# A change to a kernel

A Trainium2 kernel in Tile for eight cores. Each change is traced through the code before it is run; then its result is given, and at the end why.

## The inputs

From the reference program:

~~~python
D_MODEL = 2048
BATCH = 1
SEQ = 256
DEPTH = 1
HEAD_DIM = D_MODEL // 16
FOX_HEADS = 6
SWA_HEADS = 6
SWA_KV_HEADS = 2
MEM_HEADS = 4
MEM_LEN = 256
WINDOW = 128
Q_BLOCK = 128
D_FF = 5632
EPS = 1e-6
NEG_INF = -1e30
FOX_W = FOX_HEADS * HEAD_DIM
SWA_Q_W = SWA_HEADS * HEAD_DIM
SWA_KV_W = SWA_KV_HEADS * HEAD_DIM
MEM_W = MEM_HEADS * HEAD_DIM
MIX_WIDTH = FOX_W + SWA_Q_W + MEM_W
IN_SPLITS = [FOX_W, FOX_W, FOX_W, FOX_HEADS, SWA_Q_W, SWA_KV_W, SWA_KV_W, MEM_W]
IN_WIDTH = int(sum(IN_SPLITS))
IN_CUTS = [int(c) for c in np.cumsum(IN_SPLITS)[:-1]]
kernel_name = "hybrid_fox_swa_memory_macaron"
_drawn_inputs = setup_float32
def setup_float32(seed: int = 0) -> dict:
    key = jax.random.key(0)
    ks = jax.random.split(key, 32)
    f32 = jnp.float32
    def w(k, shape, fan_in):
        return jax.random.normal(k, shape, f32) * (fan_in ** -0.5)
    def gain(k, shape):
        return 1.0 + 0.02 * jax.random.normal(k, shape, f32)
    L = DEPTH
    return {
        "x": jax.random.normal(ks[0], (BATCH, SEQ, D_MODEL), f32),
        "mem": jax.random.normal(ks[1], (BATCH, MEM_LEN, D_MODEL), f32),
        "ffn1_norm": gain(ks[2], (L, D_MODEL)),
        "ffn1_gate": w(ks[3], (L, D_MODEL, D_FF), D_MODEL),
        "ffn1_up": w(ks[4], (L, D_MODEL, D_FF), D_MODEL),
        "ffn1_down": w(ks[5], (L, D_FF, D_MODEL), D_FF),
        "mix_norm": gain(ks[6], (L, D_MODEL)),
        "mem_norm": gain(ks[7], (L, D_MODEL)),
        "w_in": w(ks[8], (L, D_MODEL, IN_WIDTH), D_MODEL),
        "forget_bias": jax.random.uniform(ks[9], (L, FOX_HEADS), f32, 1.0, 4.0),
        "w_mem_k": w(ks[10], (L, D_MODEL, MEM_W), D_MODEL),
        "w_mem_v": w(ks[11], (L, D_MODEL, MEM_W), D_MODEL),
        "fox_q_gain": gain(ks[12], (L, HEAD_DIM)),
        "fox_k_gain": gain(ks[13], (L, HEAD_DIM)),
        "swa_q_gain": gain(ks[14], (L, HEAD_DIM)),
        "swa_k_gain": gain(ks[15], (L, HEAD_DIM)),
        "swa_sinks": jax.random.normal(ks[16], (L, SWA_HEADS), f32),
        "mem_q_gain": gain(ks[17], (L, HEAD_DIM)),
        "mem_k_gain": gain(ks[18], (L, HEAD_DIM)),
        "w_out": w(ks[19], (L, MIX_WIDTH, D_MODEL), MIX_WIDTH),
        "ffn2_norm": gain(ks[20], (L, D_MODEL)),
        "ffn2_gate": w(ks[21], (L, D_MODEL, D_FF), D_MODEL),
        "ffn2_up": w(ks[22], (L, D_MODEL, D_FF), D_MODEL),
        "ffn2_down": w(ks[23], (L, D_FF, D_MODEL), D_FF),
    }
def setup_float32(seed=0):
    import zlib
    import numpy as np
    out = dict(_drawn_inputs(seed))
    spreads = {}
    factors = {'ffn1_norm': 6.214,
     'mix_norm': 6.513,
     'mem_norm': 8.0,
     'fox_q_gain': 8.0,
     'fox_k_gain': 8.0,
     'swa_q_gain': 8.0,
     'swa_k_gain': 8.0,
     'swa_sinks': 103.597,
     'mem_q_gain': 8.0,
     'mem_k_gain': 8.0,
     'ffn2_norm': 7.552}
    for name, (base, spread) in spreads.items():
        noise = np.random.default_rng([zlib.crc32(name.encode()), seed]).standard_normal(out[name].shape)
        drawn = base * np.exp(spread * noise) if base else spread * noise
        out[name] = __import__('jax').numpy.asarray(drawn.astype(out[name].dtype))
    for name, factor in factors.items():
        out[name] = (out[name] * factor).astype(out[name].dtype)
    return out
def setup_inputs():
    return {k: jnp.asarray(v).astype(jnp.bfloat16) for k, v in setup_float32(0).items()}
~~~

## The kernel

This version passes the check below. Parts that the changes do not touch are left out, as marked.

~~~python
import numpy as np
import ml_dtypes
from contextlib import ExitStack
from concourse import bass, mybir
AF = mybir.ActivationFunctionType
ALU = mybir.AluOpType
AX = mybir.AxisListType
f16 = mybir.dt.float16
bf16 = mybir.dt.bfloat16
f32 = mybir.dt.float32
G8 = [list(range(8))]
EPS = 1e-6
NEG = -1e30
AXES = ("core_a", "core_b", "hbm")
FC = 704
HS = 16.0
AHEAD = 760 * 1024
LNEXP = "natural_log_exp_and_others"
SILU = "silu_and_others"
def input_shard_spec():
    col = (None, None, AXES)
    return {
        "ffn1_gate": col, "ffn1_up": col, "ffn1_down": (None, AXES, None),
        "ffn2_gate": col, "ffn2_up": col, "ffn2_down": col,
        "w_out": col,
        "w_mem_k": (None, None, ("core_b", "hbm")),
        "w_mem_v": (None, None, ("core_b", "hbm")),
        "mem": (None, AXES, None),
        "mix_norm": (None, AXES),
        "ffn2_norm": (None, AXES),
    }
# ... lines 32 to 43 left out
TYPES = ("fq", "fk", "sq", "sk", "mq", "mk")
# ... lines 45 to 79 left out
def steps(pid, vals):
    e = vals[0]
    for c in range(1, 8):
        d = vals[c] - vals[c - 1]
        if d:
            e = (pid >= c) * d + e
    return e
def kernel(tc, ins, outs):
    nc = tc.nc
    out = outs[0]
    V, S, T, SY, PO = nc.vector, nc.scalar, nc.tensor, nc.sync, nc.gpsimd
# ... lines 91 to 103 left out
    with ExitStack() as es:
# ... lines 105 to 108 left out
        def bank(tag, shape, dt=f32, name=None):
            return pp.tile(shape, dt, tag=tag, name=name or tag)
        def t_(name, shape, dt=f32, tag=None):
            return sb.tile(shape, dt, tag=tag or name, name=name)
        loads = []
        def load(o, i, **kw):
            ld = SY.dma_start(out=o, in_=i, **kw)
            ahead = 0
            for prev, size in reversed(loads):
                ahead += size
                if ahead >= AHEAD + size:
                    tc.add_manual_dep(ld.ins, prev.ins.name, mybir.DependencyInfo(mybir.DependencyClass.Sync, mybir.DependencyReason.DATA), reason="load pacing")
                    break
            loads.append((ld, 2 * int(np.prod(o.shape))))
            return ld
        queue = []
        def pump(n, after):
            for i in range(n):
                if queue:
                    ld = queue.pop(0)()
                    if i == 0:
                        tc.add_manual_dep(ld.ins, after.ins.name, mybir.DependencyInfo(mybir.DependencyClass.Sync, mybir.DependencyReason.DATA), reason="loads behind the exchange")
        def rng(eng, e, lo, hi):
            return eng.snap(e).with_bounds(min_val=lo, max_val=hi) if not isinstance(e, int) else e
        def rstd_(o, i, n, bias=None):
            S.activation(o, i, AF.Ln, scale=1.0 / n, bias=bias if bias is not None else 0.0)
            S.activation(o, o, AF.Exp, scale=-0.5)
# ... lines 136 to 141 left out
        S.dma_start(out=grow1[:], in_=ins["ffn1_norm"][0].rearrange("(k p) -> k p", p=128))
        identb = t_("identb", [128, 128], bf16)
        S.dma_start(out=identb[:], in_=d_identb[:, :])
# ... lines 145 to 147 left out
        PO.dma_start(out=tab[:], in_=d_tab[bass.ds(pidp, 1), :, :].rearrange("c p n -> (c p) n"))
        ident32 = t_("ident32", [128, 128])
        PO.dma_start(out=ident32[:], in_=d_ident32[:, :])
        grow = t_("grow", [10, 128], bf16)
        PO.dma_start(out=grow[0:2], in_=ins["mix_norm"][0].rearrange("(k p) -> k p", p=128))
        PO.dma_start(out=grow[2:4], in_=ins["ffn2_norm"][0].rearrange("(k p) -> k p", p=128))
# ... lines 154 to 156 left out
        PO.dma_start(out=gmemb[:], in_=ins["mem_norm"][0].rearrange("(q p j) -> p q j", q=4, j=4))
        pos = t_("pos", [128, 2])
        PO.dma_start(out=pos[:], in_=d_pos[:, :])
        fbs = t_("fbs", [128, 12], bf16)
        PO.dma_start(out=fbs[:, 0:6], in_=ins["forget_bias"][0:1, :].to_broadcast([128, 6]))
        PO.dma_start(out=fbs[:, 6:12], in_=ins["swa_sinks"][0:1, :].to_broadcast([128, 6]))
        wgu, mix = {}, {}
        def load_x(tb, c0, c1):
            load(xs[tb][:, c0:c1], xv[:, tb, c0:c1])
        def gu_tiles(ffn, ci, ks):
            w = t_(f"wgu{ffn}_{ci}", [128, 4, 2 * FC], bf16, tag=f"wgu{ci}")
            mx = t_(f"wmx{ffn}_{ci}", [128, 4, 2, 64], bf16, tag=f"wmx{ci}")
            for n, k in enumerate(ks):
                wgu[ffn, k] = (w, n, mx)
            mix[ffn, ci] = (mx, w[:].rearrange("p k (a f) -> p k a f", a=2))
            return w
        def load_gu(ffn, ci, ks, hs=(0, 2)):
            w = wgu[ffn, ks[0]][0]
            for h in hs:
                for part, nm in enumerate(("gate", "up")):
                    src = ins[f"ffn{ffn}_{nm}"][0].rearrange("(k p) f -> p k f", p=128)
                    k0 = ks[h]
                    sl = src[:, k0:k0 + 2, :] if ks[1] - ks[0] == 1 else src[:, k0:k0 + 3:2, :]
                    load(w[:, h:h + 2, part * FC:(part + 1) * FC], sl)
        def mix_copy(ffn, ci, h):
            mx, wv_ = mix[ffn, ci]
            V.tensor_copy(mx[:, h:h + 2], wv_[:, h:h + 2, :, 640:704])
        CH1 = [[4 * c + i for i in range(4)] for c in range(4)]
        CH2 = [[0, 2, 4, 6], [8, 10, 12, 14], [1, 3, 5, 7], [9, 11, 13, 15]]
        for c in range(4):
            gu_tiles(1, c, CH1[c])
# ... lines 188 to 204 left out
        load(masks[:], d_mask[:, :].rearrange("p (a b) -> p a b", a=3))
        negut = t_("negut", [128, 2, 256], f16)
        load(negut[:], d_negu[:, :, :])
        xown = t_("xown", [128, 2, 256], bf16)
        load(xown[:], xv[:, :, bass.ds(pid * 256, 256)])
        w_in = ins["w_in"][0]
        wf = t_("wf", [128, 2, 6], bf16)
        load(wf[:], w_in[bass.ds(pid * 256, 256), 2304:2310].rearrange("(a p) f -> p a f", p=128))
        wd1 = []
        for dc in range(4):
            w = t_(f"wd1_{dc}", [128, 6, 512], bf16, tag=f"wd{dc}")
            cs = slice(dc * 512, dc * 512 + 512)
            load(w[:, 0:3, :], ins["ffn1_down"][0][0:384, cs].rearrange("(j p) d -> p j d", p=128))
            load(w[:, 3:5, :], ins["ffn1_down"][0][384:640, cs].rearrange("(j p) d -> p j d", p=128))
            load(w[0:64, 5, :], ins["ffn1_down"][0][640:704, cs])
            wd1.append(w)
        wi = w_in.rearrange("(k p) f -> p k f", p=128)
        wp = [t_(f"wp{b}", [128, 16, 256], bf16) for b in range(2)]
        for b, cols in enumerate((COL0, COL1)):
            off = rng(SY, steps(pid, cols), 0, 4102 - 256)
            for h in (0, 8):
                ld = lambda b=b, h=h, off=off: load(wp[b][:, h:h + 8, :], wi[:, h:h + 8, bass.ds(off, 256)])
                if b == 0:
                    ld()
                else:
                    queue.append(ld)
        wm = [t_(f"wm{n}", [128, 4, 4, 128], bf16) for n in range(2)]
        for n, nm in enumerate(("w_mem_k", "w_mem_v")):
            queue.append(lambda n=n, nm=nm: load(wm[n][:], ins[nm][0].rearrange("(q p j) f -> p q j f", q=4, j=4)))
        wo = t_("wo", [128, 16, 256], bf16)
        for h in (0, 8):
            queue.append(lambda h=h: load(wo[:, h:h + 8, :], ins["w_out"][0][128 * h:128 * h + 1024].rearrange("(k p) f -> p k f", p=128)))
        for c in range(4):
            gu_tiles(2, c, CH2[c])
        def late_loads():
            for c in range(4):
                ks = CH2[c]
                w = wgu[2, ks[0]][0]
                for h in (0, 2):
                    for part, nm in enumerate(("gate", "up")):
                        src = ins[f"ffn2_{nm}"][0].rearrange("(k p) f -> p k f", p=128)
                        queue.append(lambda w=w, h=h, part=part, src=src, k0=ks[h]: load(w[:, h:h + 2, part * FC:(part + 1) * FC], src[:, k0:k0 + 3:2, :]))
            src = ins["ffn2_down"][0].rearrange("(r f) d -> f r d", f=FC)
            w2 = [t_(f"wd2_{i}", [128, 12, 256], bf16, tag=f"wd{i}") for i in range(4)]
            n = 4
            slots = {(5, r): (0, r) for r in range(4)}
            for jj in range(5):
                for h in (0, 4):
                    i, o = divmod(n, 12)
                    queue.append(lambda i=i, o=o, jj=jj, h=h: load(w2[i][:, o:o + 4, :], src[128 * jj:128 * jj + 128, h:h + 4]))
                    for r in range(4):
                        slots[jj, h + r] = (i, o + r)
                    n += 4
            queue.append(lambda: load(w2[0][0:64, 0:4, :], src[640:704, 0:8:2]))
            queue.append(lambda: load(w2[0][64:128, 0:4, :], src[640:704, 1:8:2]))
            return lambda jj, r: w2[slots[jj, r][0]][:, slots[jj, r][1], :]
        onesb = t_("onesb", [128, 128], bf16)
        V.memset(onesb[:], 1.0)
        ones32 = t_("ones32", [128, 128])
        V.memset(ones32[:], 1.0)
        epst = t_("epst", [128, 1])
        V.memset(epst[:], EPS)
        mhalf = t_("mhalf", [128, 1])
        V.memset(mhalf[:], -0.5)
        sendq = [t_(f"sendq{h}", [128, 10, 128], f16) for h in range(2)]
        for h in range(2):
            PO.memset(sendq[h][:], 0.0)
        pw = bank("t0", [128, 128], f32, "pw")
        for i in range(34):
            T.matmul(pw[:], warm[:], warm[:], start=True, stop=True)
        ident16 = t_("ident16", [128, 128], f16)
        identr = t_("identr", [128, 128], bf16)
        PO.tensor_copy(ident16[:], identb[:])
        PO.tensor_scalar(identr[:], identb[:], 2.0 / HS, None, op0=ALU.mult)
        t18 = t_("t18", [128, 18])
# ... lines 280 to 284 left out
        def split16(dst, col, nm, E=PO):
            lo = t_(nm, [128, 1])
            E.tensor_scalar(dst[:, 0, :], ones32[:], col, None, op0=ALU.mult)
            E.tensor_tensor(lo[:], col, dst[:, 0, 0:1], op=ALU.subtract)
            E.tensor_scalar(dst[:, 1, :], ones32[:], lo[:], None, op0=ALU.mult)
        isq = t_("isq", [128, 2, 128], bf16)
        selc = t_("selc", [112, 128], bf16)
# ... lines 292 to 301 left out
        split16(lfs, tab[:, 40:41], "lfsw")
        S.preload_act_table_set(LNEXP)
        pg1 = bank("t1", [128, 16], bf16, "pg1")
        T.transpose(pg1[:], grow1[:], identb[0:16, 0:16])
        g1 = t_("g1", [128, 16])
# ... lines 307 to 309 left out
        def x_part(h, c):
            parts = ((0, 2, 0), (2, 4, 1)) if h == 0 and c == 0 else ((0, 4, 0),)
            for n, (a, b, act) in enumerate(parts):
                pt = bank(f"t{(n + c) % 2}", [128, b - a, 128], bf16, f"pt{h}{c}{a}")
                for i in range(a, b):
                    k = 4 * c + i
                    T.transpose(pt[:, i - a, :], xs[h][:, k * 128:(k + 1) * 128], identb[:])
                if act:
                    for i in range(a, b):
                        k = 4 * c + i
                        S.activation(xg1[h][:, k, :], pt[:, i - a, :], AF.Copy, scale=g1[:, k:k + 1])
                else:
                    ks = slice(4 * c + a, 4 * c + b)
                    V.tensor_tensor(xg1[h][:, ks, :], pt[:], g1[:, ks].unsqueeze(2).to_broadcast([128, b - a, 128]), op=ALU.mult)
        def x_square(h):
            for c in range(2):
                jk = t_(f"junk{h}{c}", [128, 1024], bf16, tag="mn")
                S.activation(jk[:], xs[h][:, c * 1024:(c + 1) * 1024], AF.Square, accum_out=ssqx[:, h, c:c + 1])
        def gu_banks(ffn):
            return [[bank(f"b{3 * h + i}", [128, 4, 128], f32, f"gu{ffn}_{h}_{i}") for i in range(3)] for h in range(2)]
        class GateUp:
            def __init__(self, ffn, banks, x):
                self.ffn, self.banks, self.x, self.fresh = ffn, banks, x, True
            def mm(self, n, k, last=False):
                w, i, mx = wgu[self.ffn, k]
                c0 = n % 2 * FC + n // 2 * 128
                lhs = w[:, i, c0:c0 + 128] if n < 10 else mx[:, i].rearrange("p a f -> p (a f)")
                T.matmul(self.banks[n // 4][:, n % 4, :], lhs, self.x(k), start=self.fresh and n % 4 == 0, stop=last, skip_group_check=True)
            def go(self, ks):
                for up in range(2):
                    for k in ks:
                        for n in range(up, 10, 2):
                            self.mm(n, k)
                        self.fresh = False
                for k in ks:
                    self.mm(10, k)
            def finish(self, ks, order, rbc, hl):
                pend = None
                for b in order:
# ... lines 349 to 351 left out
                    G = self.banks[b]
                    u = tp.tile([128, 2, 128], f16, tag="u16", name="u16")
                    t1 = tp.tile([128, 2, 128], f32, tag="t1", name="t1")
                    t2 = tp.tile([128, 2, 128], f16, tag="t2", name="t2")
                    S.activation(u[:], G[:, 1:4:2, :] if b < 2 else G[:, 1:3, :], AF.Copy, scale=1.0 / HS)
                    V.tensor_tensor(t1[:], G[:, 0:3:2, :], rbc.unsqueeze(1).to_broadcast([128, 2, 128]), op=ALU.mult)
                    if pend is not None:
                        yield pend[0], pend[1]()
                    if b < 2:
                        S.activation(t2[:], t1[:], AF.Silu)
                    else:
                        S.activation(t2[:, 0, :], t1[:, 0, :], AF.Silu)
                        S.activation(t2[64:128, 1, :], t1[0:64, 1, :], AF.Silu)
                    def mult(b=b, u=u, t2=t2):
                        if b < 2:
                            return V.tensor_tensor(hl[:, 2 * b:2 * b + 2, :], u[:], t2[:], op=ALU.mult)
                        V.tensor_tensor(hl[:, 4, :], u[:, 0, :], t2[:, 0, :], op=ALU.mult)
                        return V.tensor_tensor(hl[0:64, 5, :], u[64:128, 1, :], t2[64:128, 1, :], op=ALU.mult)
                    pend = (b, mult)
                yield pend[0], pend[1]()
        gu1 = [GateUp(1, b, lambda k, h=h: xg1[h][:, k, :]) for h, b in enumerate(gu_banks(1))]
        hl1 = [t_(f"hl1_{h}", [128, 6, 128], f16, tag=f"hl{h}") for h in range(2)]
        def pair(h, q):
            if h == 0:
                mix_copy(1, q // 2, 2 * (q % 2))
            gu1[h].go([2 * q, 2 * q + 1])
        tick = t_("tick", [1, 1])
        def bcast(cc, sem, o, i, then=0, **kw):
            inc = cc.remote_dma_broadcast_einops(o, i, remote_sem=cc.sems[sem], **kw)
            if then:
                pump(then, PO.memset(tick[:], 0.0))
            cc.wait_inc(cc.sems[sem], inc, acquire=[o])
        x_part(0, 0)
        pair(0, 0)
        x_part(1, 0)
# ... lines 387 to 402 left out
        pair(1, 3)
        ssm = t_("ssm", [128, 1])
        jkm = t_("jkm", [128, 512], bf16, tag="mn")
        S.activation(jkm[:], ms[:], AF.Square, accum_out=ssm[:])
        r32 = t_("r32", [128, 32], tag="warm")
        V.tensor_reduce(r32[:], ident32[:].rearrange("p (q r) -> p r q", q=4), axis=AX.X, op=ALU.add)
        same = t_("same", [128, 4, 32], tag="stgn")
        V.tensor_copy(same[:], r32[:].unsqueeze(1).to_broadcast([128, 4, 32]))
        ssx = t_("ssx", [128, 2])
        V.tensor_reduce(ssx[:], ssqx[:], axis=AX.X, op=ALU.add)
        rcx = t_("rcx", [128, 2])
        rstd_(rcx[:], ssx[:], 2048, epst[:])
        dg = t_("dg", [128, 2, 128], tag="k1")
        for tb in range(2):
            V.tensor_scalar(dg[:, tb, :], ident32[:], rcx[:, tb:tb + 1], None, op0=ALU.mult)
        pq = bank("t1", [128, 1], f32, "pq")
        T.matmul(pq[:], same[:].rearrange("p q r -> p (q r)"), ssm[:], start=True, stop=True)
        rcm = t_("rcm", [128, 1])
        rstd_(rcm[:], pq[:], 2048, epst[:])
        mn = t_("mn", [128, 512], f16)
        V.tensor_scalar(mn[:], ms[:], rcm[:], None, op0=ALU.mult)
        pair(0, 5)
        pb = bank("t0", [128, 256], f32, "pb")
        T.matmul(pb[:], ones32[:], dg[:].rearrange("p a b -> p (a b)"), start=True, stop=True)
        rbc1 = t_("rbc1", [128, 256])
        V.tensor_copy(rbc1[:], pb[:])
        pg = bank("t0", [128, 10], bf16, "pg")
        T.transpose(pg[:], grow[:], identb[0:10, 0:10])
        gt = t_("gt", [128, 10])
        V.tensor_copy(gt[:], pg[:])
        gmix8 = t_("gmix8", [128, 2])
        PO.tensor_scalar(gmix8[:], gt[:, 0:2], HS / 2, None, op0=ALU.mult)
        gf2 = gt[:, 2:4]
        gfx = t_("gfx", [128, 2])
        PO.tensor_scalar(gfx[:], gf2, HS / 2, None, op0=ALU.mult)
        hgt = t_("hgt", [128, 14])
# ... lines 439 to 446 left out
        PO.tensor_copy(mk0[:, 256:384], masks[:, 0, :])
        for n, m in enumerate((0, 2, 1, 0)):
            PO.tensor_scalar(mk1[:, n * 128:(n + 1) * 128], masks[:, m, :], tab[:, 37:38], None, op0=ALU.mult)
        pair(0, 6)
        S.preload_act_table_set(SILU)
        mix_copy(1, 3, 2)
        for _ in gu1[0].finish([14, 15], (0, 1, 2), rbc1[:, 0:128], hl1[0]):
            pass
        pm = bank("t1", [128, 4, 128], f16, "pm")
        for j in range(4):
            T.transpose(pm[:, j, :], mn[:, j::4], ident16[:])
        mtl = t_("mtl", [128, 4, 4, 32], f16, tag="k2")
        V.tensor_tensor(mtl[:], pm[:].rearrange("p j (q r) -> p j q r", q=4), gmemb[:].rearrange("p q j -> p j q").unsqueeze(3).to_broadcast([128, 4, 4, 32]), op=ALU.mult)
# ... lines 460 to 473 left out
        mixr = [t_(f"mixr{h}", [128, 8, 2, 128], f16, tag=("ms", "mn")[h]) for h in range(2)]
        hy = [t_(f"hy{h}", [128, 8, 2, 128], f16, tag=("xg1_0", "hy1")[h]) for h in range(2)]
        rv = hy
        stg2 = [t_(f"stg2_{h}", [8, 128]) for h in range(2)]
        mT = t_("mT", [128, 8, 4, 4, 32], f16)
        c1 = tc.collective(replica_groups=G8, shared_outs=[t[:] for p_ in (hx, stg, rq, mixr, hy) for t in p_] + [mT[:], stg2[0][:]], sems=15)
        cc = c1.__enter__()
        DB = (("t0", "t1", "b0", "b1"), ("b3", "b4", "b5", "b3"))
        def down_group(h, g):
            pd = bank(DB[h][g], [128, 4, 128], f32, f"pd{h}_{g}")
            ts = slice(h * 128, h * 128 + 128)
            for jj in range(6):
                m = 128 if jj < 5 else 64
                for d in range(4):
                    T.matmul(pd[:, d, :], wd1[g][0:m, jj, d * 128:(d + 1) * 128], hl1[h][0:m, jj, :], start=(jj == 0 and d == 0), stop=(jj == 5), skip_group_check=True)
            return V.tensor_tensor(snd[h][:, 4 * g:4 * g + 4, :], pd[:], rbc1[:, ts].unsqueeze(1).to_broadcast([128, 4, 128]), op=ALU.mult)
        x1 = t_("x1", [128, 2, 256])
        x1g = t_("x1g", [128, 2, 256], f16, tag="masks")
        xg2 = [t_(f"xg2_{h}", [128, 2, 128], f16) for h in range(2)]
        st1 = [t_(f"st1_{h}", [6, 2, 128]) for h in range(2)]
        def reduce_x1(h, tag):
            ts = slice(h * 128, h * 128 + 128)
            pd = bank(tag, [128, 2, 128], f32, f"pr{h}")
            pdf = pd[:].rearrange("p a t -> p (a t)")
            for d in range(2):
                T.matmul(pd[:, d, :], xown[:, h, d * 128:(d + 1) * 128], identr[:], start=(d == 0), stop=False, skip_group_check=True)
            for R in range(8):
                T.matmul(pdf, ident16[:], rv[h][:, R].rearrange("p a t -> p (a t)"), start=False, stop=(R == 7), skip_group_check=True)
            V.tensor_tensor(xg2[h][:], pd[:], gmix8[:].unsqueeze(2).to_broadcast([128, 2, 128]), op=ALU.mult)
            bcast(cc, 2 + h, hx[h][:], xg2[h][:], repeat="R p a t -> S p R a t")
            sq = tp.tile([128, 2, 128], bf16, tag="sq1", name="sq1")
            S.activation(sq[:], pd[:], AF.Square, scale=HS / 2)
            return sq, pd
        def stats_x1(h, stag, sq, pd, then=0):
            ts = slice(h * 128, h * 128 + 128)
            pst = bank(stag, [6, 2, 128], f32, f"pst{h}")
            for d in range(2):
                T.matmul(pst[:, 0, :], onesb[:, 0:6], sq[:, d, :], start=(d == 0), stop=False, skip_group_check=True)
            for d in range(2):
                T.matmul(pst[:, 1, :], wf[:, d, :], xg2[h][:, d, :], start=False, stop=(d == 1), skip_group_check=True)
            V.tensor_copy(st1[h][:], pst[:])
            bcast(cc, 4 + h, stg[h][:], st1[h][:], then=then, repeat="R p a t -> S (R p) a t")
            S.activation(x1[:, :, ts], pd[:], AF.Copy, scale=HS / 2)
            for d in range(2):
                S.activation(x1g[:, d, ts], pd[:, d, :], AF.Copy, scale=gfx[:, d:d + 1])
        e0 = rng(V, steps(pidv, DST0), 0, 6)
        e1 = [rng(V, steps(pidv, [x[a] for x in DST1]), 0, 7) for a in range(2)]
        class Proj:
            def __init__(self, h, tags, ftag):
                self.h = h
                self.pj = [bank(tags[b], [128, 2, 128], f32, f"pj{h}_{b}") for b in range(2)]
                self.pF = bank(ftag, [128, 4, 128], f32, f"pF{h}")
                self.sq = t_(f"sqp{h}", [128, 4, 128], bf16, tag="sqp")
                for b in range(2):
                    w = t_(f"stgn{h}{b}", [48, 128], tag="stgn")
                    V.tensor_scalar(w[:], stg[h][:, 0, :], ccol[:, b, 0:1], ccol[:, b, 1:2], op0=ALU.mult, op1=ALU.add)
                    V.tensor_copy(stgb[0:48, b, :], w[:])
                    V.tensor_tensor(stgb[64:112, b, :], w[:], stgb[0:48, b, :], op=ALU.subtract)
            def mms(self, b, a):
                for k in range(16):
                    T.matmul(self.pj[b][:, a, :], wp[b][:, k, a * 128:(a + 1) * 128], hx[self.h][:, k // 2, k % 2, :], start=(a == 0 and k == 0), stop=(k == 15), skip_group_check=True)
                if a:
                    S.activation(self.sq[:, 2 * b:2 * b + 2, :], self.pj[b][:], AF.Square)
            def norm(self, b):
                pF, sq, pj = self.pF, self.sq, self.pj[b]
                fac = t_(f"fac{self.h}{b}", [128, 2, 128], tag="fac")
                T.matmul(pF[:, 2 * b:2 * b + 2, :], selc[:], stgb[:, b, :].unsqueeze(1).to_broadcast([112, 2, 128]), start=(b == 0), stop=False, skip_group_check=True)
                T.matmul(pF[:, 2 * b:2 * b + 2, :].rearrange("p a t -> p (a t)"), isq[:, b, :], sq[:, 2 * b:2 * b + 2, :].rearrange("p a t -> p (a t)"), start=False, stop=True, skip_group_check=True)
                rstd_(fac[:], pF[:, 2 * b:2 * b + 2, :], 128)
                if b == 0:
                    return V.scalar_tensor_tensor(sendq[self.h][:, bass.ds(e0, 2), :], pj[:], hg[:, 0:1], fac[:], op0=ALU.mult, op1=ALU.mult)
                for a in range(2):
                    dst = sendq[self.h][:, bass.ds(e1[a], 3), :][:, 0:3:2, :]
                    r = V.scalar_tensor_tensor(dst, pj[:, a:a + 1, :].to_broadcast([128, 2, 128]), hg[:, 1:2], fac[:, a:a + 1, :].to_broadcast([128, 2, 128]), op0=ALU.mult, op1=ALU.mult)
                return r
        def gates(h, tag):
            pc = bank(tag, [128, 2], f32, f"pc{h}")
            T.matmul(pc[:, 0:1], stg[h][:, 0, :], tab[0:48, 46:47], start=True, stop=False, skip_group_check=True)
            T.matmul(pc[:, 1:2], stg[h][:, 1, :], tab[0:48, 45:46], start=False, stop=True, skip_group_check=True)
            rc = t_(f"rc{h}", [128, 1])
            z = t_(f"z{h}", [128, 3])
            rstd_(rc[:], pc[:, 0:1], 2048, epst[:])
            S.activation(z[:, 0:1], pc[:, 1:2], AF.Identity, scale=rc[:], bias=sel[:, 0:1])
            S.activation(z[:, 1:2], z[:, 0:1], AF.Abs)
            S.activation(z[:, 1:2], z[:, 1:2], AF.Exp, scale=-1.0)
            S.activation(z[:, 1:2], z[:, 1:2], AF.Ln, bias=1.0)
            S.activation(z[:, 0:1], z[:, 0:1], AF.Relu, scale=-1.0)
            V.tensor_tensor(z[:, 0:1], z[:, 0:1], z[:, 1:2], op=ALU.add)
            V.tensor_scalar(z[:, 0:1], z[:, 0:1], tab[:, 38:39], tab[:, 39:40], op0=ALU.mult, op1=ALU.add)
            split16(lfb[h], z[:, 0:1], f"lf{h}", V)
# ... lines 564 to 567 left out
        def mem_k():
            nonlocal pmk, sqm
            pmk = bank("t0", [128, 256], f32, "pmk")
            for k in range(16):
                T.matmul(pmk[:], wm[0][:, k // 4, k % 4, :], mT[:, :, k % 4, k // 4, :], start=(k == 0), stop=(k == 15))
            sqm = t_("sqm", [128, 256], bf16)
            S.activation(sqm[:], pmk[:], AF.Square)
        def mem_kn():
            psm = bank("t1", [128, 256], f32, "psm")
            T.matmul(psm[:], onesb[:], sqm[:], start=True, stop=True)
            rm = t_("rm", [128, 256], tag="k1")
            rstd_(rm[:], psm[:], 128, epst[:])
            V.scalar_tensor_tensor(kk1[0][:, 1:3, :].rearrange("p a t -> p (a t)"), pmk[:], gt[:, 9:10], rm[:], op0=ALU.mult, op1=ALU.mult)
            V.tensor_copy(kk1[1][:, 1, :], kk1[0][:, 2, :])
        def mem_vp():
            nonlocal pmv, mvT
            pmv = bank("b0", [128, 256], f32, "pmv")
            for k in range(16):
                T.matmul(pmv[:], wm[1][:, k // 4, k % 4, :], mT[:, :, k % 4, k // 4, :], start=(k == 0), stop=(k == 15))
            mvT = t_("mvT", [128, 256], f16)
            S.activation(mvT[:], pmv[:], AF.Copy)
        def mem_v():
            pmt = bank("b1", [128, 2, 128], f16, "pmt")
            for mb in range(2):
                T.transpose(pmt[:, mb, :], mvT[:, mb * 128:(mb + 1) * 128], ident16[:])
            V.tensor_copy(vt[0][:, 2:4, :], pmt[:])
            V.tensor_copy(vt[1][:, 2, :], pmt[:, 1, :])
# ... lines 595 to 602 left out
        def flat(t):
            return t[:].rearrange("p a t -> p (a t)")
        sc, pr, ptp, pT = {}, {}, {}, {}
        def prior(h, tag):
            w0 = 128 + 128 * h
            s = bank(tag, [128, w0 + 256], f32, f"sc{h}")
            sc[h] = s
            o = 128 * h
            T.matmul(s[:, 0:w0], identb[:], mk0[:, o:o + w0], start=True, stop=False, skip_group_check=True)
            T.matmul(s[:, w0:w0 + 256], identb[:], mk1[:, 256 * h:256 * h + 256], start=False, stop=False, skip_group_check=True)
            for hl in range(2):
                T.matmul(s[:, w0:w0 + 256], lfs[:, hl, :], negut[:, 0, :], start=False, stop=False, skip_group_check=True)
                T.matmul(s[:, w0 + 128:w0 + 256], lfs[:, hl, :], negut[:, 1, 128:256], start=False, stop=False, skip_group_check=True)
        def decay0(h):
            s = sc[h]
            for hl in range(2):
                for tb in range(h + 1):
                    T.matmul(s[:, 128 * tb:128 * (h + 1)], lfb[tb][:, hl, :], negut[:, tb, 128 * tb:128 * (h + 1)], start=False, stop=False, skip_group_check=True)
        def scores(h, vtag):
            w0 = 128 + 128 * h
            s = sc[h]
            q = flat(rq[h])
            V.tensor_copy(kk1[h][:, 0, :], rq[h][:, 0, :])
            for tb in range(h + 1):
                T.matmul(s[:, 128 * tb:128 * tb + 128], q[:, bass.ds(iA0, 128)], flat(rq[tb])[:, bass.ds(iK0, 128)], start=False, stop=True, skip_group_check=True)
            k_lo = flat(kk1[0])[:, bass.ds(m1, 128)]
            k_hi = flat(kk1[0])[:, bass.ds(m2, 128)] if h == 0 else flat(kk1[1])[:, bass.ds(m1, 128)]
            for n, kk in enumerate((k_lo, k_hi)):
                T.matmul(s[:, w0 + 128 * n:w0 + 128 * n + 128], q[:, bass.ds(iA1, 128)], kk, start=False, stop=True, skip_group_check=True)
            pv = bank(vtag, [128, 2, 128], f16, f"pv{h}")
            T.transpose(pv[:, 0, :], q[:, bass.ds(iV0, 128)], ident16[:])
            T.transpose(pv[:, 1, :], rq[h][:, 1, :], ident16[:])
            mx = t_(f"mx{h}", [128, 2])
            nm = t_(f"nm{h}", [128, 2])
            e = t_(f"es{h}", [128, 2])
            pr[h] = t_(f"pr{h}", [128, w0 + 256], f16)
            rs = t_(f"rs{h}", [128, 2])
            parts = (slice(0, w0), slice(w0, w0 + 256))
            for n, sl in enumerate(parts):
                V.tensor_reduce(mx[:, n:n + 1], s[:, sl], axis=AX.X, op=ALU.max)
                V.scalar_tensor_tensor(nm[:, n:n + 1], mx[:, n:n + 1], -1.0, nsink[:, h, n:n + 1], op0=ALU.mult, op1=ALU.min)
            V.tensor_copy(vt[h][:, 0:2, :], pv[:])
            for n, sl in enumerate(parts):
                S.activation(pr[h][:, sl], s[:, sl], AF.Exp, bias=nm[:, n:n + 1], accum_out=rs[:, n:n + 1])
                S.activation(e[:, n:n + 1], sink[:, h, n:n + 1], AF.Exp, bias=nm[:, n:n + 1])
            for n, sl in enumerate(parts):
                V.tensor_tensor(rs[:, n:n + 1], rs[:, n:n + 1], e[:, n:n + 1], op=ALU.add)
                V.reciprocal(rs[:, n:n + 1], rs[:, n:n + 1])
                V.tensor_scalar(pr[h][:, sl], pr[h][:, sl], rs[:, n:n + 1], None, op0=ALU.mult)
        oT = [t_(f"oT{h}", [128, 2, 128], f16) for h in range(2)]
        def attend_t(h, ttag):
            n = 3 + h
            pt = bank(ttag, [128, n, 128], f16, f"ptp{h}")
            for i in range(n):
                T.transpose(pt[:, i, :], pr[h][:, i * 128:(i + 1) * 128], ident16[:])
            w = t_(f"pT{h}", [128, n, 128], f16)
            V.tensor_copy(w[:], pt[:])
            pT[h] = w
        def attend(h, otag):
            n, w = 3 + h, pT[h]
            po = bank(otag, [128, 2, 128], f32, f"po{h}")
            for tb in range(h + 1):
                T.matmul(po[:, 0, :], vt[tb][:, 0, :], w[:, tb, :], start=(tb == 0), stop=(tb == h), skip_group_check=True)
            v_lo = flat(vt[0])[:, bass.ds(v2, 128)]
            v_hi = flat(vt[0])[:, bass.ds(v3, 128)] if h == 0 else flat(vt[1])[:, bass.ds(v2, 128)]
            T.matmul(po[:, 1, :], v_lo, w[:, h + 1, :], start=False, stop=False, skip_group_check=True)
            T.matmul(po[:, 1, :], v_hi, w[:, h + 2, :], start=False, stop=True, skip_group_check=True)
            return S.activation(oT[h][:], po[:], AF.Copy)
        def kmap(s, R):
            swa = SWA0[R] if s == 0 else SWA1[R]
            if swa is not None:
                return 6 + swa
            return R if s == 0 else 12 + R
        x2 = t_("x2", [128, 2, 256])
        xg3 = [t_(f"xg3_{h}", [128, 2, 128], f16) for h in range(2)]
        st2 = [t_(f"st2_{h}", [1, 128]) for h in range(2)]
        rbc2 = [t_(f"rbc2_{h}", [128, 128]) for h in range(2)]
        rc2 = [t_(f"rc2_{h}", [128, 1]) for h in range(2)]
        def outproj(h, cc, mixr, hy, sem):
            ts = slice(h * 128, h * 128 + 128)
            py = bank("t0", [128, 2, 128], f32, f"py{h}")
            for d in range(2):
                for s in range(2):
                    for R in range(8):
                        T.matmul(py[:, d, :], wo[:, kmap(s, R), d * 128:(d + 1) * 128], mixr[:, R, s, :], start=(d == 0 and s == 0 and R == 0), stop=(s == 1 and R == 7), skip_group_check=True)
            for d in range(2):
                V.scalar_tensor_tensor(xg3[h][:, d, :], py[:, d, :], gf2[:, d:d + 1], x1g[:, d, ts], op0=ALU.mult, op1=ALU.add)
            bcast(cc, sem, hy[:], xg3[h][:], then=(0, 100)[h], repeat="R p a t -> S p R a t")
            V.tensor_tensor(x2[:, :, ts], py[:], x1[:, :, ts], op=ALU.add)
            sq = tp.tile([128, 2, 128], bf16, tag="sq1", name="sq2")
            S.activation(sq[:], x2[:, :, ts], AF.Square)
            return sq
        def stats_x2(h, cc, stg2, sem, sq):
            pst = bank("t1", [1, 128], f32, f"pst2_{h}")
            for d in range(2):
                T.matmul(pst[:], onesb[:, 0:1], sq[:, d, :], start=(d == 0), stop=(d == 1))
            V.tensor_copy(st2[h][:], pst[:])
            bcast(cc, sem, stg2[:], st2[h][:], repeat="R p t -> S (R p) t")
        def rstd2(h, stg2):
            pb2 = bank("t1", [128, 132], f32, f"pb2_{h}")
            T.matmul(pb2[:, 128:129], stg2[:], ones32[0:8, 0:1], start=True, stop=True, skip_group_check=True)
            V.tensor_scalar(rc2[h][:], pb2[:, 128:129], 1.0 / 2048, EPS, op0=ALU.mult, op1=ALU.add)
            PO.tensor_tensor(rc2[h][:], rc2[h][:], mhalf[:], op=ALU.pow)
            dg2 = t_(f"dg2_{h}", [128, 128], tag="stgn")
            V.tensor_scalar(dg2[:], ident32[:], rc2[h][:], None, op0=ALU.mult)
            V.tensor_scalar(rc2[h][:], rc2[h][:], HS / 2, None, op0=ALU.mult)
            return pb2, dg2
        def rbc2_(h, pb2, dg2):
            T.matmul(pb2[:, 0:128], ones32[:], dg2[:], start=True, stop=True, skip_group_check=True)
            V.tensor_copy(rbc2[h][:], pb2[:, 0:128])
        x2T = [t_(f"x2T{h}", [128, 256], tag=f"k{h + 1}") for h in range(2)]
        def x2_t(h):
            px = bank(f"t{h}", [128, 256], f32, f"px{h}")
            for d in range(2):
                T.matmul(px[:, d * 128:(d + 1) * 128], x2[:, d, h * 128:(h + 1) * 128], ident32[:], start=(d == 0), stop=(d == 1), skip_group_check=True)
            S.activation(x2T[h][:], px[:], AF.Copy)
        late_wd2 = late_loads()
        for g in range(4):
            down_group(0, g)
        bcast(cc, 0, rv[0][:], snd[0][:], then=2, rearrange="R p (S a) t -> S p R a t")
        pair(1, 5)
        pair(1, 6)
        rA = reduce_x1(0, "t0")
        last = gu1[1].finish([14, 15], (0, 1, 2), rbc1[:, 128:256], hl1[1])
        next(last)
        stats_x1(0, "t1", *rA)
        bcast(cc, 14, mT[:].rearrange("p r j q m -> p r (j q m)"), mtl[:].rearrange("p j q m -> p (j q m)"), then=3, repeat="R p f -> S p R f")
        for _ in last:
            pass
        S.preload_act_table_set(LNEXP)
        pA = Proj(0, ("b0", "b1"), "b2")
        pA.mms(0, 0)
# ... lines 735 to 738 left out
        pA.norm(1)
        bcast(cc, 6, rq[0][:], sendq[0][:, 0:8], then=7, rearrange="R p S t -> S p R t")
        gates(0, "t1")
        mem_k()
        prior(0, "b2")
        mem_kn()
        mem_vp()
        decay0(0)
        scores(0, "t0")
        down_group(1, 0)
        mem_v()
        down_group(1, 1)
        down_group(1, 2)
        attend_t(0, "t1")
        attend(0, "t0")
        bcast(cc, 8, mixr[0][:], oT[0][:], repeat="R p s t -> S p R s t")
        down_group(1, 3)
        bcast(cc, 1, rv[1][:], snd[1][:], then=1, rearrange="R p (S a) t -> S p R a t")
        sq = outproj(0, cc, mixr[0], hy[0], 10)
        rB = reduce_x1(1, "b3")
        stats_x1(1, "t1", *rB, then=4)
        for c in range(2):
            mix_copy(2, c, 0)
            mix_copy(2, c, 2)
        stats_x2(0, cc, stg2[0], 12, sq)
        pB = Proj(1, ("b4", "b5"), "b3")
        pB.mms(0, 0)
        pB.mms(0, 1)
        pB.mms(1, 0)
        pB.norm(0)
        pB.mms(1, 1)
        x2_t(0)
        pB.norm(1)
        bcast(cc, 7, rq[1][:], sendq[1][:, 0:8], then=3, rearrange="R p S t -> S p R t")
        gates(1, "t1")
        gu2 = [GateUp(2, b, lambda k, h=h: hy[h][:, k // 2, k % 2, :]) for h, b in enumerate(gu_banks(2))]
        hh = [t_(f"hh{h}", [128, 6, 128], f16, tag=f"hl{h}") for h in range(2)]
        ha = [[t_(f"ha{h}_{b}", [128, 8, 2, 128], f16, tag=((("ms", "mn")[h], f"wp{h}", f"wm{h}"))[b]) for b in range(3)] for h in range(2)]
        og = [t_(f"og{h}", [128, 8, 256], bf16, tag=f"hx{h}") for h in range(2)]
        def last2(h, cc):
            for b, _ in gu2[h].finish(CH2[3], (2, 0, 1), rbc2[h][:], hh[h]):
                bcast(cc, 4 * h + b, ha[h][b][:], hh[h][:, 2 * b:2 * b + 2, :], repeat="R p j t -> S p R j t")
        def pair_rows(h):
            S.activation(ha[h][2][64:128, 0:8:2, 1, :], ha[h][2][0:64, 1:8:2, 1, :], AF.Copy)
        for h in range(2):
            PO.memset(hh[h][64:128, 5, :], 0.0)
        prior(1, "b3")
        gu2[0].go(CH2[0])
        decay0(1)
        scores(1, "b5")
        gu2[0].go(CH2[1][:3])
        mix_copy(2, 2, 0)
        mix_copy(2, 2, 2)
        attend_t(1, "b4")
        r2 = rstd2(0, stg2[0])
        gu2[0].go(CH2[1][3:])
        attend(1, "b5")
        bcast(cc, 9, mixr[1][:], oT[1][:], then=3, repeat="R p s t -> S p R s t")
        gu2[0].go(CH2[2])
        rbc2_(0, *r2)
        sq = outproj(1, cc, mixr[1], hy[1], 11)
        S.preload_act_table_set(SILU)
        c1.__exit__(None, None, None)
        c3 = tc.collective(replica_groups=G8, shared_outs=[o[:] for h in range(2) for o in (*ha[h], og[h])] + [stg2[1][:]], sems=10, stream="second")
        cc = c3.__enter__()
        mix_copy(2, 3, 0)
        mix_copy(2, 3, 2)
        last2(0, cc)
        gu2[1].go(CH2[0])
        stats_x2(1, cc, stg2[1], 9, sq)
        x2_t(1)
        gu2[1].go(CH2[1])
        r2 = rstd2(1, stg2[1])
        pair_rows(0)
        gu2[1].go(CH2[2])
        rbc2_(1, *r2)
        last2(1, cc)
        ob = [t_(f"ob{h}", [128, 256], bf16, tag=("sqm", "mvT")[h]) for h in range(2)]
        def down2(h, cc):
            pe = bank(f"t{h}", [128, 256], f32, f"pe{h}")
            for jj in (4, 5, 0, 1, 2, 3):
                for r in range(8 if jj < 5 else 4):
                    lhs = ha[h][jj // 2][:, r if jj < 5 else 2 * r, jj % 2, :]
                    T.matmul(pe[:], lhs, late_wd2(jj, r), start=(jj == 4 and r == 0), stop=(jj == 3 and r == 7), skip_group_check=True)
            V.scalar_tensor_tensor(ob[h][:], pe[:], rc2[h][:], x2T[h][:], op0=ALU.mult, op1=ALU.add)
            for q in range(1 + h):
                ps = slice(64 * q, 64 * q + 64) if h else slice(0, 128)
                bcast(cc, 4 * h + 3 + q, og[h][ps], ob[h][ps], repeat="R p f -> S p R f")
                SY.dma_start(out=out[0, h * 128 + ps.start:h * 128 + ps.stop, :].rearrange("p (r d) -> p r d", r=8), in_=og[h][ps])
        down2(0, cc)
        pair_rows(1)
        down2(1, cc)
        c3.__exit__(None, None, None)
~~~

## The check

Each version is built for the chip and then run in the instruction-level simulator with its race detector on. The run must end, and the outputs must be finite and agree with the reference within bounds. A version can fail by a data race, a semaphore race, a deadlock, NaN or inf, wrong values, a read of memory that it has not written, or a refusal by the build. The simulator fills memory that was never written with NaN and refuses most reads of bytes that still belong to an earlier tile. Tile gives a tile its slot at its first write; tiles of one tag take their slots in the order in which the code first writes them, while other ready work may be reordered; a deadlock over slots is found when the kernel is built.

## Change 1, to the kernel above

~~~diff
--- before.py
+++ after.py
@@ -214,6 +214,7 @@
         for dc in range(4):
             w = t_(f"wd1_{dc}", [128, 6, 512], bf16, tag=f"wd{dc}")
             cs = slice(dc * 512, dc * 512 + 512)
+            PO.memset(w[64:128, 5, :], 0.0)
             load(w[:, 0:3, :], ins["ffn1_down"][0][0:384, cs].rearrange("(j p) d -> p j d", p=128))
             load(w[:, 3:5, :], ins["ffn1_down"][0][384:640, cs].rearrange("(j p) d -> p j d", p=128))
             load(w[0:64, 5, :], ins["ffn1_down"][0][640:704, cs])
@@ -260,6 +261,8 @@
             return lambda jj, r: w2[slots[jj, r][0]][:, slots[jj, r][1], :]
         onesb = t_("onesb", [128, 128], bf16)
         V.memset(onesb[:], 1.0)
+        onesh = t_("onesh", [128, 128], f16)
+        V.memset(onesh[:], 1.0)
         ones32 = t_("ones32", [128, 128])
         V.memset(ones32[:], 1.0)
         epst = t_("epst", [128, 1])
@@ -371,6 +374,8 @@
                 yield pend[0], pend[1]()
         gu1 = [GateUp(1, b, lambda k, h=h: xg1[h][:, k, :]) for h, b in enumerate(gu_banks(1))]
         hl1 = [t_(f"hl1_{h}", [128, 6, 128], f16, tag=f"hl{h}") for h in range(2)]
+        for h in range(2):
+            PO.memset(hl1[h][64:128, 5, :], 0.0)
         def pair(h, q):
             if h == 0:
                 mix_copy(1, q // 2, 2 * (q % 2))
@@ -412,9 +417,9 @@
         V.tensor_reduce(ssx[:], ssqx[:], axis=AX.X, op=ALU.add)
         rcx = t_("rcx", [128, 2])
         rstd_(rcx[:], ssx[:], 2048, epst[:])
-        dg = t_("dg", [128, 2, 128], tag="k1")
+        dg = t_("dg", [128, 2, 128], f16, tag="k1")
         for tb in range(2):
-            V.tensor_scalar(dg[:, tb, :], ident32[:], rcx[:, tb:tb + 1], None, op0=ALU.mult)
+            V.tensor_scalar(dg[:, tb, :], ident16[:], rcx[:, tb:tb + 1], None, op0=ALU.mult)
         pq = bank("t1", [128, 1], f32, "pq")
         T.matmul(pq[:], same[:].rearrange("p q r -> p (q r)"), ssm[:], start=True, stop=True)
         rcm = t_("rcm", [128, 1])
@@ -423,7 +428,7 @@
         V.tensor_scalar(mn[:], ms[:], rcm[:], None, op0=ALU.mult)
         pair(0, 5)
         pb = bank("t0", [128, 256], f32, "pb")
-        T.matmul(pb[:], ones32[:], dg[:].rearrange("p a b -> p (a b)"), start=True, stop=True)
+        T.matmul(pb[:], onesh[:], dg[:].rearrange("p a b -> p (a b)"), start=True, stop=True)
         rbc1 = t_("rbc1", [128, 256])
         V.tensor_copy(rbc1[:], pb[:])
         pg = bank("t0", [128, 10], bf16, "pg")
@@ -483,9 +488,8 @@
             pd = bank(DB[h][g], [128, 4, 128], f32, f"pd{h}_{g}")
             ts = slice(h * 128, h * 128 + 128)
             for jj in range(6):
-                m = 128 if jj < 5 else 64
                 for d in range(4):
-                    T.matmul(pd[:, d, :], wd1[g][0:m, jj, d * 128:(d + 1) * 128], hl1[h][0:m, jj, :], start=(jj == 0 and d == 0), stop=(jj == 5), skip_group_check=True)
+                    T.matmul(pd[:, d, :], wd1[g][:, jj, d * 128:(d + 1) * 128], hl1[h][:, jj, :], start=(jj == 0 and d == 0), stop=(jj == 5), skip_group_check=True)
             return V.tensor_tensor(snd[h][:, 4 * g:4 * g + 4, :], pd[:], rbc1[:, ts].unsqueeze(1).to_broadcast([128, 4, 128]), op=ALU.mult)
         x1 = t_("x1", [128, 2, 256])
         x1g = t_("x1g", [128, 2, 256], f16, tag="masks")
@@ -673,7 +677,7 @@
             if swa is not None:
                 return 6 + swa
             return R if s == 0 else 12 + R
-        x2 = t_("x2", [128, 2, 256])
+        x2 = t_("x2", [128, 2, 256], f16)
         xg3 = [t_(f"xg3_{h}", [128, 2, 128], f16) for h in range(2)]
         st2 = [t_(f"st2_{h}", [1, 128]) for h in range(2)]
         rbc2 = [t_(f"rbc2_{h}", [128, 128]) for h in range(2)]
@@ -703,18 +707,18 @@
             T.matmul(pb2[:, 128:129], stg2[:], ones32[0:8, 0:1], start=True, stop=True, skip_group_check=True)
             V.tensor_scalar(rc2[h][:], pb2[:, 128:129], 1.0 / 2048, EPS, op0=ALU.mult, op1=ALU.add)
             PO.tensor_tensor(rc2[h][:], rc2[h][:], mhalf[:], op=ALU.pow)
-            dg2 = t_(f"dg2_{h}", [128, 128], tag="stgn")
-            V.tensor_scalar(dg2[:], ident32[:], rc2[h][:], None, op0=ALU.mult)
+            dg2 = t_(f"dg2_{h}", [128, 128], f16, tag="stgn")
+            V.tensor_scalar(dg2[:], ident16[:], rc2[h][:], None, op0=ALU.mult)
             V.tensor_scalar(rc2[h][:], rc2[h][:], HS / 2, None, op0=ALU.mult)
             return pb2, dg2
         def rbc2_(h, pb2, dg2):
-            T.matmul(pb2[:, 0:128], ones32[:], dg2[:], start=True, stop=True, skip_group_check=True)
+            T.matmul(pb2[:, 0:128], onesh[:], dg2[:], start=True, stop=True, skip_group_check=True)
             V.tensor_copy(rbc2[h][:], pb2[:, 0:128])
         x2T = [t_(f"x2T{h}", [128, 256], tag=f"k{h + 1}") for h in range(2)]
         def x2_t(h):
-            px = bank(f"t{h}", [128, 256], f32, f"px{h}")
+            px = bank(f"t{h}", [128, 256], f16, f"px{h}")
             for d in range(2):
-                T.matmul(px[:, d * 128:(d + 1) * 128], x2[:, d, h * 128:(h + 1) * 128], ident32[:], start=(d == 0), stop=(d == 1), skip_group_check=True)
+                T.transpose(px[:, d * 128:(d + 1) * 128], x2[:, d, h * 128:(h + 1) * 128], ident16[:])
             S.activation(x2T[h][:], px[:], AF.Copy)
         late_wd2 = late_loads()
         for g in range(4):
@@ -748,30 +752,31 @@
         down_group(1, 0)
         mem_v()
         down_group(1, 1)
+        attend_t(0, "t1")
         down_group(1, 2)
-        attend_t(0, "t1")
         attend(0, "t0")
         bcast(cc, 8, mixr[0][:], oT[0][:], repeat="R p s t -> S p R s t")
         down_group(1, 3)
         bcast(cc, 1, rv[1][:], snd[1][:], then=1, rearrange="R p (S a) t -> S p R a t")
         sq = outproj(0, cc, mixr[0], hy[0], 10)
         rB = reduce_x1(1, "b3")
-        stats_x1(1, "t1", *rB, then=4)
         for c in range(2):
             mix_copy(2, c, 0)
             mix_copy(2, c, 2)
         stats_x2(0, cc, stg2[0], 12, sq)
+        x2_t(0)
+        stats_x1(1, "t1", *rB, then=4)
+        gu2 = [GateUp(2, b, lambda k, h=h: hy[h][:, k // 2, k % 2, :]) for h, b in enumerate(gu_banks(2))]
+        gu2[0].go(CH2[0][:2])
         pB = Proj(1, ("b4", "b5"), "b3")
         pB.mms(0, 0)
         pB.mms(0, 1)
         pB.mms(1, 0)
         pB.norm(0)
         pB.mms(1, 1)
-        x2_t(0)
         pB.norm(1)
         bcast(cc, 7, rq[1][:], sendq[1][:, 0:8], then=3, rearrange="R p S t -> S p R t")
         gates(1, "t1")
-        gu2 = [GateUp(2, b, lambda k, h=h: hy[h][:, k // 2, k % 2, :]) for h, b in enumerate(gu_banks(2))]
         hh = [t_(f"hh{h}", [128, 6, 128], f16, tag=f"hl{h}") for h in range(2)]
         ha = [[t_(f"ha{h}_{b}", [128, 8, 2, 128], f16, tag=((("ms", "mn")[h], f"wp{h}", f"wm{h}"))[b]) for b in range(3)] for h in range(2)]
         og = [t_(f"og{h}", [128, 8, 256], bf16, tag=f"hx{h}") for h in range(2)]
@@ -783,36 +788,38 @@
         for h in range(2):
             PO.memset(hh[h][64:128, 5, :], 0.0)
         prior(1, "b3")
-        gu2[0].go(CH2[0])
+        gu2[0].go(CH2[0][2:])
+        gu2[0].go(CH2[1][:1])
         decay0(1)
         scores(1, "b5")
-        gu2[0].go(CH2[1][:3])
+        gu2[0].go(CH2[1][1:])
         mix_copy(2, 2, 0)
         mix_copy(2, 2, 2)
+        gu2[0].go(CH2[2][:1])
         attend_t(1, "b4")
+        gu2[0].go(CH2[2][1:2])
         r2 = rstd2(0, stg2[0])
-        gu2[0].go(CH2[1][3:])
         attend(1, "b5")
         bcast(cc, 9, mixr[1][:], oT[1][:], then=3, repeat="R p s t -> S p R s t")
-        gu2[0].go(CH2[2])
+        gu2[0].go(CH2[2][2:])
         rbc2_(0, *r2)
         sq = outproj(1, cc, mixr[1], hy[1], 11)
-        S.preload_act_table_set(SILU)
         c1.__exit__(None, None, None)
         c3 = tc.collective(replica_groups=G8, shared_outs=[o[:] for h in range(2) for o in (*ha[h], og[h])] + [stg2[1][:]], sems=10, stream="second")
         cc = c3.__enter__()
+        S.preload_act_table_set(SILU)
         mix_copy(2, 3, 0)
         mix_copy(2, 3, 2)
         last2(0, cc)
         gu2[1].go(CH2[0])
         stats_x2(1, cc, stg2[1], 9, sq)
-        x2_t(1)
         gu2[1].go(CH2[1])
         r2 = rstd2(1, stg2[1])
-        pair_rows(0)
         gu2[1].go(CH2[2])
         rbc2_(1, *r2)
+        pair_rows(0)
         last2(1, cc)
+        x2_t(1)
         ob = [t_(f"ob{h}", [128, 256], bf16, tag=("sqm", "mvT")[h]) for h in range(2)]
         def down2(h, cc):
             pe = bank(f"t{h}", [128, 256], f32, f"pe{h}")
~~~

### Trace

1. Hunks in order.
 - `PO.memset(w[64:128, 5, :], 0.0)` is added on each `wd1` tile.
 - `onesh`, f16 ones, is added.
 - Both `hl1[h][64:128, 5, :]` are zeroed.
 - `dg` becomes f16 from `ident16`, and `pb` uses `onesh`.
 - `down_group` runs all six `jj` on 128 rows.
 - `x2` becomes f16.
 - `dg2` and its broadcast become f16.
 - `x2_t` becomes an f16 `T.transpose` into an f16 `px`.
 - `attend_t(0, "t1")` moves ahead of `down_group(1, 2)`.
 - `stats_x1(1, "t1", *rB, then=4)` moves below the four `mix_copy` calls for chunks 0 and 1, below `stats_x2(0, ...)` and below `x2_t(0)`.
 - `gu2` is created earlier, and `gu2[0].go` is split differently, with its first piece before `pB`.
 - The SILU preload, `x2_t(1)` and `pair_rows(0)` move.

2. Padding rows. `wd1` is [128, 6, 512]; its loads cover rows 0 to 127 of j 0..4 and rows 0 to 63 of j 5. The memset writes rows 64 to 127 of j 5, which is disjoint. `hl1` has j 0..4 whole and rows 0..63 of j 5 from `finish`; the memset covers the rest. At `jj` = 5 the product therefore adds 64 rows of 0 times 0. SBUF memsets are legal on GpSimd. Who writes each byte before the first read is settled: load plus memset, and `finish` plus memset.

3. f16 diagonals. `onesh` is written by `V.memset`, `ident16` by `PO.tensor_copy` near the top, both ahead of `dg`. The operands of `pb` are both f16. `rcx` is a reciprocal root of a mean square of x, near 1, and `rc2` is likewise below 1 in scale, so f16 holds both. The error is about 2^-11, below bf16 rounding of the weights. Tags `k1` and `stgn` take smaller tiles, so no slot grows.

4. `x2` and `px`. `V.tensor_tensor(x2[:, :, ts], py[:], x1[:, :, ts])` takes one PSUM input and writes SBUF f16. The transpose output is f16 like its input; the Trainium skill's PSUM page says that transposes write the input dtype uncast, and that unit-step, even-length runs that start on a 4-byte boundary land each element at its own address. Two 128-column runs at byte offsets 0 and 256 satisfy that. ScalarE then reads f16 from PSUM, which is allowed. This closes.

5. Banks of the moved pieces. `px0` is on `t0` after `py0`, whose last reader is the `x2` addition. `pst1` is on `t1` after `pst2_0`, whose reader is the copy into `st2[0]`. The early `gu2[0].go(CH2[0][:2])` takes `b0`, `b1`, `b2`: their earlier tiles are `pmv` (read into `mvT`), `pmt` (read into `vt`), and `sc0` (read by the exponentials). All those reads are written above it. `pB` uses `b3`, `b4`, `b5`, so no shared bank. `attend_t(0, "t1")` merely moves ahead of a group on `b5`. These close.

6. `gu2[0].go(CH2[0][:2])` takes k = 0 and 2 from chunk 0, and needs `hy[0]`, waited for in `outproj(0)`; every core sends its part before its own wait, so no cycle appears there.

7. The moved `stats_x1` carries `then=4`, that is, a `pump(4, ...)` which creates load instructions. Question: are the loads of chunks 0 and 1 all created before the four `mix_copy` calls that read them? The queue in order: `wp[1]` two, `wm` two, `wo` two, then per chunk of FFN 2 four loads: h=0 gate, h=0 up, h=2 gate, h=2 up. `late_loads()` is called before the first pump printed.

8. Counting the pops.
 - `bcast(cc, 0, ..., then=2)`: both `wp[1]` loads.
 - `bcast(cc, 14, ..., then=3)`: `wm` 0, `wm` 1, first `wo` half.
 - `bcast(cc, 6, ..., then=7)`: second `wo` half, chunk 0's four, chunk 1 h=0 gate and up.
 - `bcast(cc, 1, ..., then=1)`: chunk 1 h=2 gate.
 - `outproj(0)` uses `(0, 100)[h]` = 0, `reduce_x1(1)` passes none, and `bcast(cc, 8, ...)` none.
 Thirteen are popped; the fourteenth, chunk 1 h=2 up, is still queued. Before the change it was the first of the four popped in `stats_x1(1, ..., then=4)`, directly above the copies. The later tally agrees with this: `bcast(cc, 7, ..., then=3)` finishes chunk 2 just before `mix_copy(2, 2, 2)`. The left-out lines 735 to 738 stand where `pA` lacks four calls of the kind printed for `pB`; nothing printed pops more.

9. Following `mix_copy(2, 1, 2)`. It runs `V.tensor_copy(mx[:, 2:4], wv_[:, 2:4, :, 640:704])`, where `wv_` views `w` with `a=2`. For a = 1 this reads columns 704 + 640 to 704 + 704, that is 1344 to 1407, of k slots 2 and 3 of `wgu2_1`. The only writer of those bytes is `load(w[:, 2:4, 704:1408], ...)` for the up part. After the change, that load is created in the later `stats_x1`. Dependencies are taken from what was traced earlier, so the copy cannot wait for it; instead the load must wait for the copy.

10. What the bytes hold. `wgu2_1` has tag `wgu1`, shared with `wgu1_1` of FFN 1. Its slot was taken at the h=0 gate load, and the up columns of slots 2 and 3 have not been written under the new name. They still belong to the FFN 1 tile, or were never written if another slot was given. The read is on every core and in every schedule. The other three copies, chunk 0 both halves and chunk 1 h=0, find their loads already created.

11. Remaining places. `gu2[0].go(CH2[1][:1])` and later pieces come after the moved pump, so the main weights are loaded. `mix_copy(2, 2, ...)` follows `bcast` 7. `x2_t(1)` on `t1` follows `rbc2_(1)`, and `pair_rows(0)` still precedes `down2(0)`. No further fault shows.

12. Weighing: the one fault is certain and not a matter of timing, since program order places the copy ahead of its only writer. The forecast is that the run stops at `mix_copy(2, 1, 2)` on a read of bytes not yet written for `wgu2_1`, before any value can be compared.

Verdict before the run: it reads memory that it has not written, or goes out of bounds (chance of passing: 4 in 100).

### Result

The version read memory that it had not written, or went out of bounds.

~~~text
concourse.bass_interp.WorkerFailure: Worker process crashed during simulation: 1 (exit code 1), 7 (exit code 1)
Worker 1 raised RuntimeError: Attempt to read data for sbuf tensor wgu2_1_211 (id: 41) accessed memory that's potentially conflicting with
- wgu1_1_140 (line 112, id: 19)
(The other workers' errors are in this exception's `raised`, and on stderr.)
~~~

## Trying a fix

Steps 8 to 10 found it. `wgu2_1_211` is the chunk 1 tile that `mix_copy(2, 1, 2)` reads, and `wgu1_1_140` is its predecessor on tag `wgu1`. The repair puts the copies below the moved pump and keeps the later `stats_x1`.

~~~diff
--- before.py
+++ after.py
@@ -761,10 +761,10 @@
         sq = outproj(0, cc, mixr[0], hy[0], 10)
         rB = reduce_x1(1, "b3")
+        stats_x2(0, cc, stg2[0], 12, sq)
+        x2_t(0)
+        stats_x1(1, "t1", *rB, then=4)
         for c in range(2):
             mix_copy(2, c, 0)
             mix_copy(2, c, 2)
-        stats_x2(0, cc, stg2[0], 12, sq)
-        x2_t(0)
-        stats_x1(1, "t1", *rB, then=4)
         gu2 = [GateUp(2, b, lambda k, h=h: hy[h][:, k // 2, k % 2, :]) for h, b in enumerate(gu_banks(2))]
         gu2[0].go(CH2[0][:2])
~~~

The fourteenth load is created before all four copies, and the copies still precede `gu2[0].go(CH2[0][:2])`. The pop counts stay as they were, so chunk 2 is complete after `bcast(cc, 7, ...)` and chunk 3 after `bcast(cc, 9, ...)`. No tile or space is added. The remaining risk is a fault that the crash hid: the order of the moved exchanges, the reused banks, or the values from the f16 `x2` and diagonals. All of these traced clean, so a pass is likely. Chance of passing: 85 in 100.

The patched version passed the check.

By the code, all four loads of chunk 1 now precede their copies, and the pass shows no second fault under this check; the patched version was not run on a chip. The patch cures the fault and keeps the later `stats_x1`. It gives up the early place of chunk 0's two copies and of `mix_copy(2, 1, 0)`, which were sound there. Raising `then=1` to `then=2` in `bcast(cc, 1, ...)` is another place to mend, which no run tested.

## Why change 1 failed

The deciding rule, that bytes still belonging to an earlier tile may not be read, is the checker's, shown by the message; the queue order comes from the code. Before the change, the pump in `stats_x1` directly above the copies protected them. On a chip (not run) the copy would take FFN 1 weights into the up half of `mx` for slots 2 and 3, since the gate columns there are already loaded, and `mm(10, k)` would use them: wrong sums, by the code.

The trace in hindsight. The forecast was right. Steps 8 to 10 decided it, and the thirteen pops recount correctly. Step 8 rested partly on left-out lines 735 to 738, which could have held pops; the result settles that they did not supply the missing load. The doubt in step 10, stale tile or never written, is settled: the FFN 1 tile. The pass of the patched version bears out step 11, which found no further fault.

To carry over. When a call that pumps a load queue is moved below readers of the loaded tile, count the pops ahead of each reader and check that every load it needs has been created.
